# A change to a kernel

A Trainium2 kernel in raw Bass for eight cores. Each change is traced through the code before it is run; then its result is given, and at the end why.

## The inputs

From the reference program:

~~~python
D_MODEL = 1024
BATCH = 8
SEQ = 8192
DEPTH = 1
DEC_BATCH = 32
DEC_SEQ = 2048
PAST_LEN = 128
MIX_WIDTH = D_MODEL
W_A = MIX_WIDTH // 2
W_B = MIX_WIDTH - W_A
HEAD_DIM = 64
N_HEADS_A = W_A // HEAD_DIM
N_HEADS_B = W_B // HEAD_DIM
CONV_A = 3
CONV_B = 31
RMS_EPS = 1e-6
LN_EPS = 1e-5
IN_COLS = 4 * W_A + 3 * W_B
SPLITS = (W_A, 2 * W_A, 3 * W_A, 4 * W_A, 4 * W_A + W_B, 4 * W_A + 2 * W_B)
kernel_name = "hybrid_gated_conv_conformer_encoder"
def setup_inputs(seed: int = 0) -> dict:
    key = jax.random.key(seed)
    ks = jax.random.split(key, 16)
    f32 = jnp.float32
    D = D_MODEL
    x_prompt = jax.random.normal(ks[0], (BATCH, SEQ, D), f32)
    x_sample = jax.random.normal(ks[1], (DEC_BATCH, DEC_SEQ, D), f32)
    c_prompt = jax.random.normal(ks[2], (BATCH, D), f32)
    c_sample = jax.random.normal(ks[3], (DEC_BATCH, D), f32)
    norm_g = 1.0 + 0.02 * jax.random.normal(ks[4], (DEPTH, D), f32)
    w_ada = jax.random.normal(ks[5], (DEPTH, D, 3 * D), f32) * (D ** -0.5)
    b_ada = 0.02 * jax.random.normal(ks[6], (DEPTH, 3 * D), f32)
    w_in = jax.random.normal(ks[7], (DEPTH, D, IN_COLS), f32) * (D ** -0.5)
    conv_a_w = jax.random.normal(ks[8], (DEPTH, CONV_A, W_A), f32) * (CONV_A ** -0.5)
    conv_b_w = jax.random.normal(ks[9], (DEPTH, CONV_B, W_B), f32) * (CONV_B ** -0.5)
    conv_b_b = 0.02 * jax.random.normal(ks[10], (DEPTH, W_B), f32)
    ln_g = 1.0 + 0.02 * jax.random.normal(ks[11], (DEPTH, W_B), f32)
    ln_b = 0.02 * jax.random.normal(ks[12], (DEPTH, W_B), f32)
    w_out = jax.random.normal(ks[13], (DEPTH, MIX_WIDTH, D), f32) * (MIX_WIDTH ** -0.5)
    final_g = 1.0 + 0.02 * jax.random.normal(ks[14], (D,), f32)
    return {"x_prompt": x_prompt, "x_sample": x_sample, "c_prompt": c_prompt, "c_sample": c_sample,
            "norm_g": norm_g, "w_ada": w_ada, "b_ada": b_ada, "w_in": w_in,
            "conv_a_w": conv_a_w, "conv_b_w": conv_b_w, "conv_b_b": conv_b_b,
            "ln_g": ln_g, "ln_b": ln_b, "w_out": w_out, "final_g": final_g}
~~~

## The kernel

This version passes the check below. Parts that the changes do not touch are left out, as marked.

~~~python
import contextlib
import numpy as np
import concourse.bass as bass
import concourse.mybir as mybir
from concourse.bass_utils import run_bass_kernel_spmd
F32 = mybir.dt.float32
BF16 = mybir.dt.bfloat16
AF = mybir.ActivationFunctionType
ALU = mybir.AluOpType
D = 1024
NT = 512
INC = 3584
KB = 31
KA = 3
RMS_EPS = 1e-6
LN_EPS = 1e-5
N_CORES = 8
SEQ_WINS = (8, 2, 2, 2, 2)
PAD = 8
VW = NT + 2 * PAD
VN = 8 * VW
class Tracker:
    ENGINES = ("tensor", "vector", "scalar", "gpsimd", "sync")
# ... lines 24 to 38 left out
    def _sem(self, key):
        if key not in self.sems:
            self.nsem += 1
            self.sems[key] = self.stack.enter_context(self.nc.semaphore("sm%d" % self.nsem))
            self.count[key] = 0
        return self.sems[key]
    def _need(self, eng, evs):
        need = {}
        for ev in evs:
            if ev is None:
                continue
            k, v = ev
            if v > need.get(k, 0):
                need[k] = v
        for k, v in need.items():
            if self.waited[eng].get(k, 0) >= v:
                continue
            self.waited[eng][k] = v
            sem = self.sems[k]
            self.streams[eng].append(lambda e, sem=sem, v=v: e.wait_ge(sem, v))
    def _deps(self, eng, reads, writes):
        evs = []
        for b in reads:
            evs.append(self.lastw.get(b))
        for b in writes:
            evs.append(self.lastw.get(b))
            evs.extend(self.readers.get(b, ()))
        return evs
    def _touch(self, reads, writes):
        self.clock += 1
        for b in reads:
            self.touch[b] = self.clock
        for b in writes:
            self.touch[b] = self.clock
    def op(self, eng, fn, reads=(), writes=(), signal=True):
        self._touch(reads, writes)
        self._need(eng, self._deps(eng, reads, writes))
        self.pending[eng].append((tuple(reads), tuple(writes)))
        if signal:
            self.count[eng] += 1
            v = self.count[eng]
            sem = self.sems[eng]
            self.streams[eng].append(lambda e, fn=fn, sem=sem: fn(e).then_inc(sem, 1))
            ev = (eng, v)
            for rs, ws in self.pending[eng]:
                for b in rs:
                    self.readers.setdefault(b, []).append(ev)
                for b in ws:
                    self.lastw[b] = ev
                    self.readers[b] = []
            self.pending[eng] = []
        else:
            self.streams[eng].append(lambda e, fn=fn: fn(e))
    def dma(self, eng, fn, reads=(), writes=(), semkey=None):
        self._touch(reads, writes)
        self._sem(semkey)
        self._need(eng, self._deps(eng, reads, writes))
        self.count[semkey] += 16
        v = self.count[semkey]
        sem = self.sems[semkey]
        self.streams[eng].append(lambda e, fn=fn, sem=sem: fn(e).then_inc(sem, 16))
        ev = (semkey, v)
        for b in reads:
            self.readers.setdefault(b, []).append(ev)
        for b in writes:
            self.lastw[b] = ev
            self.readers[b] = []
        return ev
    def emit(self):
        with self.nc.Block() as block:
            for name in self.ENGINES:
                stream = self.streams[name]
                if not stream:
                    continue
                def body(e, stream=stream):
                    for f in stream:
                        f(e)
                getattr(block, name)(body)
class Ring:
    def __init__(self, name, bufs, tracker):
        self.name, self.bufs, self.t = name, bufs, tracker
        self.pinned = set()
    def next(self, pin=False):
        cands = [j for j in range(len(self.bufs)) if j not in self.pinned]
        j = min(cands, key=lambda j: self.t.touch.get((self.name, j), -1 + 0.001 * j))
        self.t.clock += 1
        self.t.touch[(self.name, j)] = self.t.clock
        if pin:
            self.pinned.add(j)
        return self.bufs[j], (self.name, j)
    def unpin(self, key):
        self.pinned.discard(key[1])
def build_nc(seq_wins=SEQ_WINS):
    nseq = len(seq_wins)
    nwin = sum(seq_wins)
    wseq, wfirst, wlast = [], [], []
    for s, n in enumerate(seq_wins):
        for t in range(n):
            wseq.append(s)
            wfirst.append(t == 0)
            wlast.append(t == n - 1)
    nc = bass.Bass("TRN2", target_bir_lowering=False, dynamic_dma_scratch_size=8192)
    x_d = nc.dram_tensor("x", [nwin * 2 * NT, D], F32, kind="ExternalInput").ap()
    cT_d = nc.dram_tensor("cT", [D, nseq], F32, kind="ExternalInput").ap()
    ng_d = nc.dram_tensor("ngT", [128, 8], F32, kind="ExternalInput").ap()
    wada_d = nc.dram_tensor("w_ada", [D, 3 * D], F32, kind="ExternalInput").ap()
    badaT_d = nc.dram_tensor("b_adaT", [128, 24], F32, kind="ExternalInput").ap()
    bgate_d = nc.dram_tensor("b_gate", [nseq, D], F32, kind="ExternalInput").ap()
    win_d = nc.dram_tensor("w_in", [D, INC], F32, kind="ExternalInput").ap()
    ca_d = nc.dram_tensor("caT", [128, 4 * KA], F32, kind="ExternalInput").ap()
    wsel_d = nc.dram_tensor("wsel", [128, 256], F32, kind="ExternalInput").ap()
    cbb_d = nc.dram_tensor("cbbT", [128, 8], F32, kind="ExternalInput").ap()
    lng_d = nc.dram_tensor("lngT", [128, 8], F32, kind="ExternalInput").ap()
    lnb_d = nc.dram_tensor("lnbT", [128, 8], F32, kind="ExternalInput").ap()
    wout_d = nc.dram_tensor("w_out", [D, D], F32, kind="ExternalInput").ap()
    fg_d = nc.dram_tensor("fg", [1, D], F32, kind="ExternalInput").ap()
    y_d = nc.dram_tensor("y", [nwin * 2 * NT, D], F32, kind="ExternalOutput").ap()
    gate_d = nc.dram_tensor("gate_scratch", [nseq, D], F32).ap()
    U_d = nc.dram_tensor("u_scratch", [nwin, 2, 4, 128, VW], BF16).ap()
    x4 = x_d.rearrange("(w m q) d -> w q m d", m=NT, q=2)
    y4 = y_d.rearrange("(w m q) d -> w q m d", m=NT, q=2)
    with contextlib.ExitStack() as st:
        def sb(name, shape, dt):
            return st.enter_context(nc.sbuf_tensor(name, shape, dt))
        def ps(name, shape, dt):
            return st.enter_context(nc.psum_tensor(name, shape, dt))
        T = Tracker(nc, st)
        w_in_sb = sb("w_in_sb", [128, 8, INC], BF16)
        w_out_sb = sb("w_out_sb", [128, 8, D], BF16)
        WC = sb("WC", [128, 128, 32], BF16)
# ... lines 169 to 171 left out
        rmask = sb("rmask", [128, 2], F32)
        identf = sb("identf", [128, 128], F32)
        mhalf = sb("mhalf", [128, 4], F32)
        dmy = sb("dmy", [128, 2], F32)
# ... lines 176 to 183 left out
        lnb = sb("lnb_sb", [128, 8], F32)
        gsT = sb("gsT", [128, 8, nseq], F32)
        shT = sb("shT", [128, 8, nseq], F32)
        fg_bc = sb("fg_bc", [128, D], F32)
        xs = sb("xs", [128, 4, D], BF16)
        hT2 = [sb("hT%d" % i, [128, 8, NT], BF16) for i in range(2)]
        UR = Ring("u", [sb("u%d" % i, [128, VW], BF16) for i in range(4)], T)
        t1 = [sb("t1%d" % i, [128, 4, NT + 2], BF16) for i in range(2)]
        ga = sb("ga", [128, 4, NT], BF16)
        gst = sb("gst", [128, 4, NT], BF16)
        yA = [sb("yA%d" % i, [128, 4, NT], BF16) for i in range(2)]
        yB = sb("yB", [128, 4, 2, NT], BF16)
        YP = sb("YP", [128, 8, NT], BF16)
# ... lines 197 to 205 left out
        XB = Ring("xb", [sb("xb%d" % i, [128, D], F32) for i in range(7)], T)
        TP = Ring("tp", [sb("tp%d" % i, [128, NT], F32) for i in range(6)], T)
        PB = Ring("pb", [ps("pb%d" % i, [128, NT], F32) for i in range(8)], T)
        VR = Ring("V", Vt, T)
        wsel = gst[:].rearrange("p j t -> p (j t)").bitcast(F32)[:, 0:256]
        GSK = [("gs", j) for j in range(4)]
        stage, VK = [], {}
        for name, t_, n in (("hT1", hT2[1], 2), ("w_out", w_out_sb, 4), ("WC", WC, 2), ("V0", Vt[0], 2), ("V1", Vt[1], 2),
                            ("yB", yB, 2), ("YP", YP, 2)):
            dims = " ".join("abc"[:len(t_.shape) - 1])
            f = t_[:].rearrange("p %s -> p (%s)" % (dims, dims)).bitcast(F32)
            VK[name] = [("vs", len(stage) + i) for i in range(n)]
            stage += [f[:, i * D:(i + 1) * D] for i in range(n)]
        VS = Ring("vs", stage, T)
        cur = {"eidx": 0}
        def small_load(t, d, key, eng="sync"):
            T.dma(eng, lambda e: e.dma_start(out=t, in_=d), writes=[key], semkey=("ld", key))
        small_load(cT_sb[:], cT_d.rearrange("(k p) s -> p k s", p=128), "cT")
        T.op("gpsimd", lambda e: e.memset(identf[:], 0.0), writes=["identf"])
        T.op("gpsimd", lambda e: e.affine_select(out=identf[:], in_=identf[:], compare_op=ALU.not_equal, fill=1.0,
                                                 base=0, pattern=[[-1, 128]], channel_multiplier=1),
             reads=["identf"], writes=["identf"])
        T.op("gpsimd", lambda e: e.memset(mhalf[:], -0.5), writes=["mhalf"])
        T.op("gpsimd", lambda e: e.memset(ones1[:], 1.0), writes=["ones1"])
# ... lines 230 to 233 left out
        for i in range(4):
            T.op("gpsimd", lambda e, i=i: e.memset(UR.bufs[i][:], 0.0), writes=[("u", i)])
        T.op("scalar", lambda e: e.activation(out=scT[:, :, 0:nseq], in_=cT_sb[:], func=AF.Silu), reads=["cT", "scT"], writes=["scT"])
        def consts():
            iv = identf[:].rearrange("p (x q) -> p q x", q=2)
            for q in range(2):
                T.op("vector", lambda e, q=q: e.tensor_reduce(out=rmask[:, q:q + 1], in_=iv[:, q, :], axis=mybir.AxisListType.X, op=ALU.add),
                     reads=["identf"], writes=[("rm", q)])
            for t, key, val in ((Bn, "Bn", -1.0 / 64), (Bm, "Bm", 1.0 / 64)):
                tv = t[:].rearrange("p (x q) -> p q x", q=2)
                T.op("vector", lambda e, t=t: e.memset(t[:], 0.0), writes=[key])
                for g in range(4):
                    rows = slice(32 * g, 32 * g + 32)
                    for q in range(2):
                        T.op("vector", lambda e, tv=tv, q=q, val=val, g=g, rows=rows: e.tensor_scalar(
                            out=tv[rows, q, 16 * g:16 * g + 16], in0=ones[rows, 0:16], scalar1=rmask[rows, q:q + 1],
                            scalar2=val, op0=ALU.mult, op1=ALU.mult),
                             reads=[("ga", 0), ("rm", q)], writes=[key])
        def build_conv_w():
            E16 = identf
            T.op("vector", lambda e: e.tensor_tensor(out=identf[:, 0:64], in0=identf[:, 0:64], in1=identf[:, 64:128], op=ALU.add),
                 reads=["identf"], writes=["identf"])
            T.op("vector", lambda e: e.tensor_reduce(out=identf[:, 64:80], in_=identf[:, 0:64].rearrange("p (c k) -> p c k", k=4),
                                                     axis=mybir.AxisListType.X, op=ALU.add), reads=["identf"], writes=["identf"])
            T.op("vector", lambda e: e.tensor_scalar(out=E16[:, 0:16], in0=E16[:, 64:80], scalar1=0.5, scalar2=None, op0=ALU.mult),
                 reads=["identf"], writes=["identf"])
            for n in range(4):
                out = WC[:, n * 32:(n + 1) * 32, :].rearrange("p n (c q) -> p n c q", q=2)
                in0 = E16[:, 0:16].unsqueeze(1).unsqueeze(3).to_broadcast([128, 32, 16, 2])
                in1 = wsel[:, n * 64:(n + 1) * 64].rearrange("p (n q) -> p n q", q=2).unsqueeze(2).to_broadcast([128, 32, 16, 2])
                T.op("vector" if n % 2 == 0 else "gpsimd", lambda e, out=out, in0=in0, in1=in1: e.tensor_tensor(
                    out=out, in0=in0, in1=in1, op=ALU.mult), reads=["identf"] + GSK, writes=[("WC", n)] + VK["WC"])
        def load_w(blk, kh, after=()):
            c = slice(blk * NT, (blk + 1) * NT)
            k0 = kh * 4
            T.dma("gpsimd", lambda e: e.dma_start(out=w_in_sb[:, k0:k0 + 4, c],
                                                  in_=win_d[k0 * 128:(k0 + 4) * 128, c].rearrange("(k p) c -> p k c", p=128)),
                  reads=list(after), writes=[("w_in", blk, kh)], semkey=("wl", blk, kh))
        a_bufs = {}
        def a_load(w, q, subs, after=()):
            for sub in subs:
                xbuf, xkey = XB.next(pin=True)
                T.dma("sync", lambda e, xbuf=xbuf, sub=sub: e.dma_start(out=xbuf[:], in_=x4[w, q, sub * 128:(sub + 1) * 128, :]),
                      reads=list(after), writes=[xkey], semkey=("xl",) + xkey)
                a_bufs[(q, sub)] = (xbuf, xkey)
        def a_square(q, sub):
            xbuf, xkey = a_bufs[(q, sub)]
            c = 4 * q + sub
            jb, jkey = TP.next()
            T.op("scalar", lambda e: e.activation(out=jb[:].bitcast(BF16), in_=xbuf[:], func=AF.Square, accum_out=ssA[:, c:c + 1]),
                 reads=[xkey], writes=[jkey, ("ssA", c)])
        def a_scale(q, half):
            k = 2 * q + half
            c = slice(2 * k, 2 * k + 2)
            T.op("vector", lambda e: e.tensor_scalar(out=msA[:, c], in0=ssA[:, c], scalar1=1.0 / D, scalar2=RMS_EPS, op0=ALU.mult, op1=ALU.add),
                 reads=[("ssA", 2 * k), ("ssA", 2 * k + 1)], writes=[("msA", k)])
            T.op("gpsimd", lambda e: e.tensor_tensor(out=rsA[:, c], in0=msA[:, c], in1=mhalf[:, 0:2], op=ALU.pow),
                 reads=[("msA", k), "mhalf"], writes=[("rsA", k)])
            for sub in (2 * half, 2 * half + 1):
                xbuf, xkey = a_bufs[(q, sub)]
                r = 4 * q + sub
                T.op("gpsimd", lambda e, xbuf=xbuf, sub=sub, r=r: e.tensor_scalar(out=xs[:, sub, :], in0=xbuf[:], scalar1=rsA[:, r:r + 1],
                                                                             scalar2=1.0, op0=ALU.mult, op1=ALU.mult),
                     reads=[xkey, ("rsA", k)], writes=[("xs", sub)])
                XB.unpin(xkey)
        def a_half(q, half):
            a_square(q, 2 * half)
            a_square(q, 2 * half + 1)
            a_scale(q, half)
        def a_transpose(q, eng="sync"):
            for kc in range(8):
                T._need(eng, [T.lastw.get(("hT", q, kc))] + T.readers.get(("hT", q, kc), []))
            if q == 1:
                T._need(eng, T._deps(eng, [], VK["hT1"]))
            for sub in range(4):
                T.dma(eng, lambda e, sub=sub: e.dma_start_transpose(out=hT2[q][:, :, sub * 128:(sub + 1) * 128], in_=xs[:, sub, :]),
                      reads=[("xs", sub)], writes=[("hTr", q, sub)], semkey=("tr", q, sub))
        def a_mod(w, q, kcs=range(8)):
            s = wseq[w]
            for kc in kcs:
                T.op("vector", lambda e, kc=kc: e.tensor_scalar(out=hT2[q][:, kc, :], in0=hT2[q][:, kc, :], scalar1=gsT[:, kc, s:s + 1],
                                                                scalar2=shT[:, kc, s:s + 1], op0=ALU.mult, op1=ALU.add),
                     reads=["gsT", "shT"] + [("hTr", q, b) for b in range(4)], writes=[("hT", q, kc)])
        def mod_load(kc, third, ring, pin=False):
            xbuf, xkey = ring.next(pin=pin)
            T.dma("sync", lambda e: e.dma_start(out=xbuf[:, :], in_=wada_d[kc * 128:(kc + 1) * 128, third * D:(third + 1) * D]),
                  writes=[xkey], semkey=("xl",) + xkey)
            return xbuf, xkey
        mbank, mbkey = PB.next(pin=True)
        def mod_mm(kc, third, buf):
            xbuf, xkey = buf
            for h in range(2):
                g = (1 - third) * 2 + h
                T.op("tensor", lambda e, h=h, g=g: e.matmul(
                    mbank[32 * g:32 * g + 32, :], lhsT=scT[:, kc, :], rhs=xbuf[:, h * NT:(h + 1) * NT],
                    start=(kc == 0), stop=(kc == 7), tile_position=(0, 32 * g)),
                    reads=["scT", xkey], writes=[mbkey], signal=(h == 1))
        def mod_finish():
            mbuf, mkey = XB.next(pin=True)
            T.op("vector", lambda e: e.tensor_copy(out=mbuf[:, 0:NT], in_=mbank[:]), reads=[mbkey], writes=[mkey])
            PB.unpin(mbkey)
            mt, mtkey = PB.next()
            for b in range(4):
                T.op("tensor", lambda e, b=b: e.transpose(out=mt[:, b * 128:(b + 1) * 128], in_=mbuf[:, b * 128:(b + 1) * 128], identity=identf[:]),
                     reads=[mkey, "identf"], writes=[mtkey], signal=(b == 3))
            mt5 = mt[:].rearrange("p (b t h c) -> p t h b c", b=4, t=2, h=2)
            for third, dst, dkey in ((1, gsT, "gsT"), (0, shT, "shT")):
                bias = badaT[:, third * 8:third * 8 + 8].rearrange("p (h b) -> p h b", h=2).unsqueeze(3).to_broadcast([128, 2, 4, nseq])
                T.op("vector", lambda e, third=third, dst=dst, bias=bias: e.tensor_tensor(
                    out=dst[:].rearrange("p (h b) s -> p h b s", h=2), in0=mt5[:, 1 - third, :, :, 0:nseq], in1=bias, op=ALU.add),
                    reads=[mtkey, "badaT"], writes=[dkey])
                if third == 1:
                    T.op("vector", lambda e: e.tensor_tensor(out=gsT[:], in0=gsT[:], in1=ngT[:].unsqueeze(2).to_broadcast([128, 8, nseq]), op=ALU.mult),
                         reads=["gsT", "ngT"], writes=["gsT"])
            XB.unpin(mkey)
        gate_st = {}
        def gate_load(kc):
            gate_st[kc] = mod_load(kc, 2, VS, pin=True)
        def gate_piece(kc):
            if kc == 0:
                gate_st["bank"] = PB.next(pin=True)
                gate_st["bias"] = TP.next(pin=True)
                bb, bk = gate_st["bias"]
                T._need("sync", T._deps("sync", [], [bk]))
                for q in range(4):
                    T.dma("sync", lambda e, q=q: e.dma_start(out=bb[32 * q:32 * q + nseq, 0:256], in_=bgate_d[:, q * 256:(q + 1) * 256]),
                          writes=[(bk, q)], semkey=("gb", q))
            bank, bkey = gate_st["bank"]
            xbuf, xkey = gate_st[kc]
            for q in range(4):
                T.op("tensor", lambda e, q=q: e.matmul(
                    bank[32 * q:32 * q + 32, 0:256], lhsT=scT[:, kc, :], rhs=xbuf[:, q * 256:(q + 1) * 256],
                    start=(kc == 0), stop=(kc == 7), tile_position=(0, 32 * q)),
                    reads=["scT", xkey], writes=[bkey], signal=(q == 3))
            VS.unpin(xkey)
            if kc == 7:
                bb, bk = gate_st["bias"]
                for q in range(4):
                    T.op("vector", lambda e, q=q: e.tensor_tensor(out=bb[32 * q:32 * q + nseq, 0:256], in0=bank[32 * q:32 * q + nseq, 0:256],
                                                                  in1=bb[32 * q:32 * q + nseq, 0:256], op=ALU.add),
                         reads=[bkey, (bk, q)], writes=[(bk, q)])
                    T.dma("sync", lambda e, q=q: e.dma_start(out=gate_d[:, q * 256:(q + 1) * 256], in_=bb[32 * q:32 * q + nseq, 0:256]),
                          reads=[(bk, q)], writes=[("gate_d", q)], semkey=("st_gate", q))
                T.readers.setdefault(bk, []).extend(ev for q in range(4) for ev in T.readers[(bk, q)])
                TP.unpin(bk)
                PB.unpin(bkey)
        wst = {}
        def wout_gate(s):
            wst["g"] = XB.next(pin=True)
            gbuf, gkey = wst["g"]
            T.dma("sync", lambda e: e.dma_start(out=gbuf[:], in_=gate_d[s:s + 1, :].partition_broadcast(128)),
                  reads=[("gate_d", q) for q in range(4)], writes=[gkey], semkey=("xl",) + gkey)
        def wout_load(kc):
            wst[kc] = XB.next(pin=True)
            buf, key = wst[kc]
            T.dma("sync", lambda e: e.dma_start(out=buf[:], in_=wout_d[kc * 128:(kc + 1) * 128, :]),
                  writes=[key], semkey=("xl",) + key)
        def wout_mul(kc):
            if kc == 0:
                T._need("gpsimd", T._deps("gpsimd", [], VK["w_out"]))
            gbuf, gkey = wst["g"]
            buf, key = wst.pop(kc)
            T.op("gpsimd", lambda e: e.tensor_tensor(out=w_out_sb[:, kc, :], in0=buf[:], in1=gbuf[:], op=ALU.mult),
                 reads=[gkey, key], writes=[("w_out", kc)])
            XB.unpin(key)
            if kc == 7:
                XB.unpin(gkey)
        def mm1(q, col0):
            bank, bkey = PB.next()
            blk = col0 // NT
            for kc in range(8):
                T.op("tensor", lambda e, bank=bank, kc=kc: e.matmul(bank[:], lhsT=w_in_sb[:, kc, col0:col0 + 128], rhs=hT2[q][:, kc, :],
                                                                    start=(kc == 0), stop=(kc == 7)),
                     reads=[("w_in", blk, kc // 4), ("hT", q, kc)], writes=[bkey], signal=(kc == 7))
            return bank, bkey
        def act_to(t, tkey, bank, bkey, func, scale=1.0):
            T.op("scalar", lambda e: e.activation(out=t[:], in_=bank[:], func=func, scale=scale), reads=[bkey], writes=[tkey])
        def mul_to(dst, dkey, t, tkey, bank, bkey):
            T.op("vector", lambda e: e.tensor_tensor(out=dst, in0=bank[:], in1=t[:], op=ALU.mult), reads=[tkey, bkey], writes=[dkey])
        held = {}
        def first_of(kind, w, q, j):
            blk, func, scale = {"glu": (5, AF.Tanh, 0.5), "a1": (0, AF.Copy, 1.0), "a2": (3, AF.Silu, 1.0)}[kind]
            bank, bkey = mm1(q, blk * NT + j * 128)
            t, tkey = TP.next(pin=True)
            act_to(t, tkey, bank, bkey, func, scale)
            held[(kind, j)] = (t, tkey)
        def second_of(kind, w, q, j):
            blk = {"glu": 4, "a1": 2, "a2": 1}[kind]
            bank, bkey = mm1(q, blk * NT + j * 128)
            t, tkey = held.pop((kind, j))
            if kind == "glu":
                ub, ukey = UR.next()
                T.op("vector", lambda e: e.scalar_tensor_tensor(out=ub[:, PAD:PAD + NT], in0=t[:], scalar=1.0, in1=bank[:], op0=ALU.add, op1=ALU.mult),
                     reads=[tkey, bkey], writes=[ukey])
                lo, hi = 0 if wfirst[w] else PAD, VW if wlast[w] else PAD + NT
                T.dma("sync", lambda e: e.dma_start(out=u_rows(w, q, j, lo, hi - lo), in_=ub[:, lo:hi]),
                      reads=[ukey], writes=[("U", q, j, w)], semkey=("uw",) + ukey)
                sides = ([] if wfirst[w] else [(w - 1, PAD + NT, PAD)]) + ([] if wlast[w] else [(w + 1, 0, NT)])
                if len(sides) == 2:
                    dst = u_rows(w - 1, q, j, PAD + NT, PAD)
                    dst = bass.AP(dst.tensor, dst.offset, [[VW, 128], [2 * 8 * 128 * VW - PAD - NT, 2], [1, PAD]])
                    src = ub[:].rearrange("p (a t) -> p a t", t=PAD)[:, 1:NT // PAD + 1:NT // PAD - 1, :]
                    T.dma("sync", lambda e: e.dma_start(out=dst, in_=src),
                          reads=[ukey], writes=[("Uh", q, j, w)], semkey=("uh",) + ukey)
                else:
                    for ww, c, m in sides:
                        T.dma("sync", lambda e, ww=ww, c=c, m=m: e.dma_start(out=u_rows(ww, q, j, c, PAD), in_=ub[:, m:m + PAD]),
                              reads=[ukey], writes=[("Uh", q, j, w)], semkey=("uh",) + ukey)
            elif kind == "a1":
                mul_to(t1[q][:, j, q:q + NT], ("t1", q, j), t, tkey, bank, bkey)
            else:
                mul_to(ga[:, j, :], ("ga", j), t, tkey, bank, bkey)
            TP.unpin(tkey)
        def u_rows(w, q, j, c, n):
            return U_d[w, 1 - q, j, :, c:c + n]
        def zb(q, j):
            bank, bkey = mm1(q, 3072 + j * 128)
            T.op("scalar", lambda e: e.activation(out=gst[:, j, :], in_=bank[:], func=AF.Silu), reads=[bkey], writes=[("gs", j)])
        def g_move(q):
            T._need("sync", T._deps("sync", [], VK["YP"]))
            for h in range(2):
                T.dma("sync", lambda e, h=h: e.dma_start(out=YP[q::2, h::2, :], in_=gst[64 * h:64 * h + 64, :, :]),
                      reads=GSK, writes=[("yp", u, q) for u in range(h, 8, 2)], semkey=("gm", q, h))
        def t1_halo(w):
            keys = [("t1", 1, j) for j in range(4)]
            if wfirst[w]:
                T.op("gpsimd", lambda e: e.memset(t1[1][:, :, 0:1], 0.0), writes=keys)
            else:
                T.op("gpsimd", lambda e: e.tensor_copy(out=t1[1][:, :, 0:1], in_=t1[1][:, :, NT:NT + 1]), reads=keys, writes=keys)
        def conv_a(w, q, j):
            E, O = t1[0], t1[1]
            if q == 0:
                terms = (O[:, j, 0:NT], E[:, j, 0:NT], O[:, j, 1:NT + 1])
            else:
                terms = (E[:, j, 0:NT], O[:, j, 1:NT + 1], E[:, j, 1:NT + 1])
            acc, akey = TP.next()
            keys = [("t1", 0, j), ("t1", 1, j), "caT"]
            T.op("vector", lambda e: e.tensor_scalar(out=acc[:], in0=terms[0], scalar1=caT[:, j * KA:j * KA + 1], scalar2=None, op0=ALU.mult),
                 reads=keys, writes=[akey])
            for k in (1, 2):
                T.op("vector", lambda e, k=k: e.scalar_tensor_tensor(out=acc[:], in0=terms[k], scalar=caT[:, j * KA + k:j * KA + k + 1],
                                                                     in1=acc[:], op0=ALU.mult, op1=ALU.add),
                     reads=keys + [akey], writes=[akey])
            if q == 1 and not wlast[w]:
                T.op("gpsimd", lambda e: e.tensor_copy(out=accl[:, j:j + 1], in_=acc[:, NT - 1:NT]), reads=[akey], writes=[("accl", j)])
            yt, yk = out_y["yA"][q]
            T.op("vector", lambda e: e.tensor_tensor(out=yt[:, j, :], in0=acc[:], in1=ga[:, j, :], op=ALU.mult),
                 reads=[akey, ("ga", j)], writes=[yk(j)])
        def patch(p):
            if wlast[p]:
                return
            cv = caT[:].rearrange("p (j k) -> p j k", k=KA)[:, :, 2]
            T.op("vector", lambda e: e.tensor_tensor(out=ptmp[:], in0=t1[0][:, :, 0], in1=cv, op=ALU.mult),
                 reads=[("t1", 0, j) for j in range(4)] + ["caT"], writes=["ptmp"])
            T.op("vector", lambda e: e.tensor_tensor(out=ptmp[:], in0=ptmp[:], in1=accl[:], op=ALU.add),
                 reads=["ptmp"] + [("accl", j) for j in range(4)], writes=["ptmp"])
            T.op("vector", lambda e: e.tensor_tensor(out=yA[1][:, :, NT - 1], in0=ptmp[:], in1=ga[:, :, NT - 1], op=ALU.mult),
                 reads=["ptmp"] + [("ga", j) for j in range(4)], writes=[("yA", 1, j) for j in range(4)])
        vst, cst = {}, {}
        out_y = {"yB": (yB, "yB"), "yA": [(yA[0], lambda j: ("yA", 0, j)), (yA[1], lambda j: ("yA", 1, j))]}
        def vread(p, j):
            buf, key = VR.next(pin=True)
            vst[(p, j)] = (buf, key)
            T._need("sync", T._deps("sync", [], VK["V%d" % key[1]]))
            for par in range(2):
                q = 1 - par
                deps = [("U", q, j, p)] + ([] if wfirst[p] else [("Uh", q, j, p - 1)]) + ([] if wlast[p] else [("Uh", q, j, p + 1)])
                src = U_d[p, par, j]
                src = bass.AP(src.tensor, src.offset + par, [[VN, 16], [1, 4], [1, VN - 4]])
                T.dma("sync", lambda e, par=par, src=src: e.dma_start(
                    out=buf[64 * par:64 * par + 64, :, :].rearrange("p g t -> p (g t)")[:, 0:VN - 4], in_=src),
                    reads=deps, writes=[(key, par)], semkey=("vl", key, par))
# ... lines 506 to 522 left out
        def add4(us):
            a, b, c, d = [cst[u][2:] for u in us]
            for (x, xk), (y, yk) in ((a, b), (c, d), (a, c)):
                T.op("vector", lambda e, x=x, y=y: e.tensor_tensor(out=x[:], in0=x[:], in1=y[:], op=ALU.add), reads=[xk, yk], writes=[xk])
        def quad(hh):
            return range(4 * hh, 4 * hh + 4)
        def conv_mean(hh):
            vv, vvkey = cst[4 * hh][2:]
            mb, mbk = PB.next()
            T.op("tensor", lambda e: e.matmul(mb[:], lhsT=Bn[:], rhs=vv[:], start=True, stop=True), reads=["Bn", vvkey], writes=[mbk])
            m, mkey = TP.next(pin=True)
            T.op("scalar", lambda e: e.activation(out=m[:], in_=mb[:], func=AF.Copy), reads=[mbk], writes=[mkey])
            cst[("m", hh)] = (m, mkey)
        def ln_center(hh):
            m, mkey = cst.pop(("m", hh))
            for u in quad(hh):
                bank, bkey, vv, vvkey = cst[u]
                T.op("vector", lambda e, bank=bank, u=u: e.scalar_tensor_tensor(out=bank[:], in0=bank[:], scalar=cbb[:, u:u + 1], in1=m[:],
                                                                               op0=ALU.add, op1=ALU.add),
                     reads=[bkey, mkey, "cbb"], writes=[bkey])
                T.op("scalar", lambda e, bank=bank, vv=vv: e.activation(out=vv[:], in_=bank[:], func=AF.Square), reads=[bkey], writes=[vvkey])
            TP.unpin(mkey)
        def ln_var(hh):
            vv, vvkey = cst[4 * hh][2:]
            vb, vbkey = PB.next(pin=True)
            T.op("tensor", lambda e: e.matmul(vb[:], lhsT=Bm[:], rhs=vv[:], start=True, stop=True), reads=["Bm", vvkey], writes=[vbkey])
            for u in quad(hh):
                sqr.unpin(cst[u][3])
            cst[("v", hh)] = (vb, vbkey)
        def ln_act(hh):
            vb, vbkey = cst.pop(("v", hh))
            r, rkey = TP.next(pin=True)
            T.op("scalar", lambda e: e.activation(out=dmy[:, 0:1], in_=ones1[:, 0:1], func=AF.Ln), reads=["ones1"], writes=["dmy0"])
            T.op("scalar", lambda e: e.activation(out=vb[:], in_=vb[:], func=AF.Ln, bias=LN_EPS, scale=1.0), reads=[vbkey], writes=[vbkey])
            T.op("scalar", lambda e: e.activation(out=r[:], in_=vb[:], func=AF.Exp, scale=-0.5), reads=[vbkey], writes=[rkey])
            PB.unpin(vbkey)
            T.op("scalar", lambda e: e.activation(out=dmy[:, 1:2], in_=mhalf[:, 0:1], func=AF.Silu), reads=["mhalf"], writes=["dmy1"])
            cst[("r", hh)] = (r, rkey)
# ... lines 561 to 575 left out
        def y_move(hh, yb):
            T._need("sync", T._deps("sync", [], VK["yB"]))
            yt, yk = yb
            for q in range(2):
                for h in range(2):
                    us = (4 * hh + h, 4 * hh + h + 2)
                    T.dma("sync", lambda e, q=q, h=h: e.dma_start(out=yt[64 * h:64 * h + 64, 2 * hh:2 * hh + 2, q, :],
                                                                  in_=YP[q::2, 4 * hh + h:4 * hh + 4:2, :]),
                          reads=[("yp", u, q) for u in us], writes=[(yk, 2 * hh, q, h), (yk, 2 * hh + 1, q, h)], semkey=("ym", hh, q, h))
        d_bufs = {}
        def d_load(p, q, subs):
            for sub in subs:
                xbuf, xkey = XB.next(pin=True)
                T.dma("sync", lambda e, xbuf=xbuf, sub=sub: e.dma_start(out=xbuf[:], in_=x4[p, q, sub * 128:(sub + 1) * 128, :]),
                      writes=[xkey], semkey=("xl",) + xkey)
                d_bufs[(p, q, sub)] = (xbuf, xkey)
        fin, todo = [], []
        def stage_d(p, q, lead=5, hooks=None, ys=None):
# ... lines 594 to 611 left out
            for n in range(8):
# ... lines 613 to 626 left out
                if hooks and n in hooks:
                    hooks[n]()
        def d_square(xbuf, xkey, p, q, sub):
            c = cur["eidx"] % 8
            cur["eidx"] += 1
            jb, jkey = TP.next()
            T.op("scalar", lambda e: e.activation(out=jb[:].bitcast(BF16), in_=xbuf[:], func=AF.Square, accum_out=ssE[:, c:c + 1]),
                 reads=[xkey], writes=[jkey, ("ssE", c)])
            fin.append((xbuf, xkey, p, q, sub, c))
            todo.append(c)
        def d_prep():
            if not todo:
                return
            c = todo.pop(0)
            T.op("vector", lambda e: e.tensor_scalar(out=msE[:, c:c + 1], in0=ssE[:, c:c + 1], scalar1=1.0 / D, scalar2=RMS_EPS,
                                                     op0=ALU.mult, op1=ALU.add), reads=[("ssE", c)], writes=[("msE", c)])
            T.op("gpsimd", lambda e: e.tensor_tensor(out=rsE[:, c:c + 1], in0=msE[:, c:c + 1], in1=mhalf[:, 0:1], op=ALU.pow),
                 reads=[("msE", c), "mhalf"], writes=[("rsE", c)])
        def d_finish():
            xbuf, xkey, p, q, sub, c = fin.pop(0)
            if c in todo:
                d_prep()
            T.op("vector", lambda e: e.scalar_tensor_tensor(out=xbuf[:], in0=xbuf[:], scalar=rsE[:, c:c + 1], in1=fg_bc[:],
                                                            op0=ALU.mult, op1=ALU.mult),
                 reads=[xkey, ("rsE", c), "fg_bc"], writes=[xkey])
            T.dma("sync", lambda e: e.dma_start(out=y4[p, q, sub * 128:(sub + 1) * 128, :], in_=xbuf[:]),
                  reads=[xkey], writes=[("ydram", xkey[1])], semkey=("xst", xkey[1]))
            XB.unpin(xkey)
        def seq(*fs):
            def run():
                for f in fs:
                    f()
            return run
        def conv4(p, hh):
            for u in quad(hh):
                conv_b(p, u)
        def fin2(hh, i):
            ln_fin((4 * hh + 2 * i, 4 * hh + 2 * i + 1))
        def norm_hooks(hh, h, mid, post):
            add(mid, h + 1, lambda: add4(quad(hh)))
            add(mid, h + 2, lambda: conv_mean(hh))
            add(mid, h + 2, lambda: ln_center(hh))
            add(mid, h + 3, lambda: add4(quad(hh)))
            add(mid, h + 4, lambda: ln_var(hh), lambda: ln_act(hh))
            add(mid, h + 5, lambda: fin2(hh, 0))
            add(post, h + 5, lambda: fin2(hh, 1))
        def steps(lst, mid, post):
            for h, (f, g) in lst:
                f()
                for k in mid.get(h, ()):
                    k()
                g()
                for k in post.get(h, ()):
                    k()
        def pairs(kind, w, q, h0):
            return [(h0 + j, (lambda j=j: first_of(kind, w, q, j), lambda j=j: second_of(kind, w, q, j))) for j in range(4)]
        def zpairs(q, h0):
            return [(h0 + i, (lambda i=i: zb(q, 2 * i), lambda i=i: zb(q, 2 * i + 1))) for i in range(2)]
        def add(d, h, *fs):
            d.setdefault(h, []).extend(fs)
        def finish_one():
            d_prep()
            if fin:
                d_finish()
        def rows_even(post, w):
            if w + 1 < nwin:
                n = w + 1
                for i in range(4):
                    add(post, 5 + 3 * i if w else 12 + i, lambda i=i: a_load(n, 0, (i,)))
                    add(post, 9 + 3 * i if w else 17 + i, lambda i=i: a_square(0, i))
                add(post, 12 if w else 18, lambda: a_scale(0, 0))
                add(post, 18 if w else 20, lambda: a_scale(0, 1))
                add(post, 21, lambda: a_transpose(0))
        def rows_odd(post, w):
            if w + 1 < nwin:
                n = w + 1
                add(post, 22, lambda: a_load(n, 1, (2, 3)))
                add(post, 24, lambda: a_half(1, 0))
                add(post, 25, lambda: a_half(1, 1), lambda: a_mod(n, 0, range(4)))
                add(post, 26, lambda: a_mod(n, 0, range(4, 8)))
                add(post, 27, lambda: a_transpose(1))
        def conv_hooks(p, mid, post):
            yb = out_y["yB"]
            add(post, 4, lambda: vread(p, 0))
            add(post, 5, lambda: vread(p, 1))
            for hh, h in enumerate((8, 14)):
                add(post, h, lambda hh=hh: conv4(p, hh))
                if hh == 0:
                    add(post, h, lambda: vread(p, 2), lambda: vread(p, 3))
                norm_hooks(hh, h, mid, post)
                add(post, h + 6, lambda hh=hh: y_move(hh, yb))
        def head(w, post):
            p = w - 1
            add(post, 0, lambda: a_mod(w, 1, range(4)))
            add(post, 1, lambda: a_mod(w, 1, range(4, 8)))
            for j in range(4):
                add(post, j, finish_one)
                add(post, (3, 5, 6, 7)[j], lambda j=j: conv_a(p, 1, j))
            if wfirst[p]:
                add(post, 6, lambda: wout_gate(wseq[p]))
                for kc in range(8):
                    add(post, 6 + kc, lambda kc=kc: wout_load(kc))
                    add(post, 8 + kc, lambda kc=kc: wout_mul(kc))
            add(post, 11, lambda: t1_halo(w), lambda: patch(p))
        def sixteen(w):
            ge, go = pairs("glu", w, 0, 0), pairs("glu", w, 1, 0)
            glu = ge[:3] + go[:2] + ge[3:] + go[2:]
            return [(h, f) for h, (_, f) in enumerate(glu)] + pairs("a1", w, 0, 8) + pairs("a1", w, 1, 12)
        def period(w):
            p = w - 1
# ... lines 737 to 757 left out
        def period_last(w):
# ... lines 759 to 761 left out
            head(w, post)
            T._need("sync", T._deps("sync", [], [("xs", i) for i in range(4)]))
            T._need("vector", T._deps("vector", [], [("xs", i) for i in range(4)]))
            XB.bufs.append(xs[:, 2:4, :].rearrange("p s d -> p (s d)").bitcast(F32))
            def last_y():
                ye = xs[:, 0:2, :].rearrange("p s (j t) -> p (s j) t", t=NT)
                out_y["yB"] = (hT2[0][:].rearrange("p (j q) t -> p j q t", q=2), "yBl")
                out_y["yA"] = [(ye, lambda j: ("yAl", j)), (gst, lambda j: ("gs", j))]
            def free_h():
                T._need("sync", T._deps("sync", [], [("hT", 0, k) for k in range(8)]))
            add(post, 14, lambda: vread(w, 0), lambda: vread(w, 1))
            add(post, 17, lambda: d_load(p, 0, (0, 1)))
            add(post, 18, lambda: d_load(p, 0, (2, 3)))
            for j in range(4):
                add(post, 17 + j, lambda j=j: conv_a(w, 0, j))
            add(post, 20, lambda: conv4(w, 0), lambda: vread(w, 2), lambda: vread(w, 3))
            add(post, 21, lambda: g_move(0))
            add(mid, 22, lambda: add4(quad(0)))
            add(mid, 23, lambda: conv_mean(0), lambda: ln_center(0))
            add(post, 24, lambda: g_move(1))
            steps(sixteen(w), mid, post)
            y_p = dict(out_y)
            last_y()
            steps(pairs("a2", w, 0, 16), mid, post)
            a2o = pairs("a2", w, 1, 22)
            steps(zpairs(0, 20) + a2o[:1] + zpairs(1, 23), mid, post)
            stage_d(p, 0, lead=2, hooks={0: lambda: add4(quad(0)), 3: seq(lambda: ln_var(0), lambda: ln_act(0)),
                                         5: lambda: fin2(0, 0), 7: lambda: fin2(0, 1)}, ys=y_p)
            mid, post = {}, {}
            d_load(p, 1, (0, 1))
            add(post, 23, lambda: conv4(w, 1), finish_one)
            add(mid, 24, lambda: add4(quad(1)))
            add(post, 24, finish_one, lambda: conv_mean(1), lambda: ln_center(1), lambda: d_load(p, 1, (2, 3)))
            add(post, 25, free_h, lambda: y_move(0, out_y["yB"]))
            steps(a2o[1:], mid, post)
            stage_d(p, 1, lead=2, hooks={0: lambda: add4(quad(1)), 2: seq(lambda: ln_var(1), lambda: ln_act(1)),
                                         3: seq(lambda: fin2(1, 0), lambda: conv_a(w, 1, 0)),
                                         4: seq(lambda: fin2(1, 1), lambda: y_move(1, out_y["yB"]), lambda: d_load(w, 0, (0, 1)), lambda: conv_a(w, 1, 1)),
                                         5: lambda: conv_a(w, 1, 2), 7: lambda: conv_a(w, 1, 3)}, ys=y_p)
            while len(fin) > 1:
                d_finish()
            d_load(w, 0, (2, 3))
            stage_d(w, 0, lead=8, hooks={3: lambda: d_load(w, 1, (0, 1)), 5: lambda: d_load(w, 1, (2, 3))})
            while len(fin) > 1:
                d_finish()
            stage_d(w, 1)
            while fin:
                d_finish()
        def start():
            a_load(0, 0, range(4))
            order = [(kc, third) for kc in range(8) for third in (1, 0)]
            bufs = [mod_load(kc, third, VS, pin=True) for kc, third in order]
            a_half(0, 0)
            a_half(0, 1)
            a_load(0, 1, range(4))
            for t, d, key in [(badaT[:], badaT_d, "badaT"), (ngT[:], ng_d, "ngT"), (caT[:], ca_d, "caT"),
                              (cbb[:], cbb_d, "cbb"), (lng[:], lng_d, "lng"), (lnb[:], lnb_d, "lnb")]:
                small_load(t, d, key, "scalar")
            T.dma("scalar", lambda e: e.dma_start(out=wsel, in_=wsel_d), writes=GSK, semkey="ld_wsel")
            a_transpose(0, "scalar")
            T.op("vector", lambda e: e.tensor_scalar(out=badaT[:, 8:16], in0=badaT[:, 8:16], scalar1=1.0, scalar2=None, op0=ALU.add),
                 reads=["badaT"], writes=["badaT"])
            consts()
            wk = [(blk, kh) for blk in (5, 4, 0, 2, 3, 1, 6) for kh in range(2)]
            for blk, kh in wk[:4]:
                load_w(blk, kh, after=[bufs[11][1]] if (blk, kh) == (5, 0) else [])
            for (kc, third), b in zip(order, bufs):
                mod_mm(kc, third, b)
                VS.unpin(b[1])
            VS.pinned.update(i for name in ("hT1", "WC") for _, i in VK[name])
            mod_finish()
            a_mod(0, 0)
            a_half(1, 0)
            a_half(1, 1)
            a_transpose(1, "scalar")
            for i, (blk, kh) in enumerate(wk[4:]):
                load_w(blk, kh, after=[("hTr", 1, b) for b in range(4)] if i == 0 else [])
        def pairs0(kind, w, q, h0):
            fs = [(first_of, j) for j in range(4)] + [(second_of, j) for j in range(4)]
            out = []
            for i in range(4):
                (f, a), (g, b) = fs[2 * i], fs[2 * i + 1]
                out.append((h0 + i, (lambda f=f, a=a: f(kind, w, q, a), lambda g=g, b=b: g(kind, w, q, b))))
            return out
        def period0():
            mid, post = {}, {}
            add(post, 2, lambda: a_mod(0, 1))
            for kc in range(8):
                add(post, 4 + kc // 2, lambda kc=kc: gate_load(kc))
                add(post, 12 + kc, lambda kc=kc: gate_piece(kc))
            add(post, 8, build_conv_w)
            add(post, 9, lambda: T.dma("sync", lambda e: e.dma_start(out=fg_bc[:], in_=fg_d.partition_broadcast(128)),
                                       writes=["fg_bc"], semkey="ld_fg"))
            add(post, 11, lambda: t1_halo(0))
            for j in range(4):
                add(post, 20 + j, lambda j=j: conv_a(0, 0, j))
            rows_even(post, 0)
            add(post, 17, lambda: a_load(1, 1, (0, 1, 2)))
            add(post, 21, lambda: g_move(0), lambda: a_load(1, 1, (3,)))
            for i in range(4):
                add(post, 22 + i, lambda i=i: a_square(1, i))
            add(post, 23, lambda: a_scale(1, 0), lambda: a_mod(1, 0, range(4)))
            add(post, 25, lambda: a_scale(1, 1), lambda: a_mod(1, 0, range(4, 8)))
            add(post, 27, lambda: g_move(1), lambda: a_transpose(1))
            steps(pairs0("glu", 0, 0, 0) + pairs0("glu", 0, 1, 4) + pairs0("a1", 0, 0, 8) + pairs0("a1", 0, 1, 12)
                  + pairs0("a2", 0, 0, 16) + zpairs(0, 20) + pairs("a2", 0, 1, 22) + zpairs(1, 26), mid, post)
        start()
        period0()
        for w in range(1, nwin):
            if w < nwin - 1:
                period(w)
            else:
                period_last(w)
        while fin:
            d_finish()
        T._need("sync", [(k, v) for k, v in T.count.items() if isinstance(k, tuple) and k[0] == "xst"])
        T.emit()
    return nc
def _core_inputs(k, x_prompt, x_sample, c_prompt, c_sample, shared):
    xs4 = x_sample[4 * k:4 * k + 4].reshape(-1, D)
    x = np.concatenate([x_prompt[k], xs4], axis=0)
    cT = np.ascontiguousarray(np.concatenate([c_prompt[k][None], c_sample[4 * k:4 * k + 4]], axis=0).T)
    m = {"x": np.ascontiguousarray(x, dtype=np.float32), "cT": cT.astype(np.float32)}
    m.update(shared)
    return m
def _wsel(w):
    wp = np.concatenate([w, np.zeros((1, w.shape[1]), np.float32)], axis=0)
    out = np.empty((2, 16, 4, 32, 4, 2), np.float32)
    for par in range(2):
        for kap in range(4):
            for s in range(4):
                for q in range(2):
                    tap = 8 * s + 2 * kap + par - q
                    out[par, :, kap, :, s, q] = wp[tap if 0 <= tap < KB else KB].reshape(32, 16).T
    return np.ascontiguousarray(out.reshape(128, 256))
def _cols(w):
    p = np.arange(512)
    j, c, g = p // 128, (p % 128) // 8, p % 8
    perm = _heads()[128 * j + 64 * (g // 4) + 16 * (g % 4) + c]
    return np.concatenate([w[:, :2048], w[:, 2048:2560][:, perm], w[:, 2560:3072][:, perm], w[:, 3072:][:, _heads()]], axis=1)
def _heads():
    n = np.arange(512)
    u, g, c = n // 64, (n % 64) // 16, n % 16
    return 64 * (4 * (u // 4) + g) + 16 * (u % 4) + c
def _unit(v):
    return np.repeat(v[_heads()].reshape(8, 64).T, 2, axis=0)
# ... lines 908 to 941 left out
~~~

## The check

Each version is built for the chip and then run in the instruction-level simulator with its race detector on. The run must end, and the outputs must be finite and agree with the reference within bounds. A version can fail by a data race, a semaphore race, a deadlock, NaN or inf, wrong values, a read of memory that it has not written, or a refusal by the build. The simulator fills memory that was never written with NaN and refuses most reads of bytes that still belong to an earlier tile.

## Change 1, to the kernel above

~~~diff
--- before.py
+++ after.py
@@ -308,6 +308,38 @@
             for sub in range(4):
                 T.dma(eng, lambda e, sub=sub: e.dma_start_transpose(out=hT2[q][:, :, sub * 128:(sub + 1) * 128], in_=xs[:, sub, :]),
                       reads=[("xs", sub)], writes=[("hTr", q, sub)], semkey=("tr", q, sub))
+        identb = yA[0][:, 0, 0:128]
+        tbanks = {}
+        def pe_transpose(q, subs):
+            for sub in subs:
+                for kc in range(8):
+                    if kc // 2 not in tbanks:
+                        tbanks[kc // 2] = PB.next(pin=True)
+                    bank, bkey = tbanks[kc // 2]
+                    bv = bank[:].bitcast(BF16)
+                    c = (kc % 2) * NT + sub * 128
+                    T.op("tensor", lambda e, bv=bv, c=c, kc=kc, sub=sub: e.transpose(
+                        out=bv[:, c:c + 128], in_=xs[:, sub, kc * 128:(kc + 1) * 128], identity=identb),
+                        reads=[("xs", sub), ("yA", 0, 0)], writes=[bkey], signal=(kc == 7))
+        def pe_mod(q):
+            s = wseq[0]
+            if q == 1:
+                for eng in ("vector", "scalar"):
+                    T._need(eng, T._deps(eng, [], VK["hT1"]))
+            for kc in range(8):
+                bank, bkey = tbanks[kc // 2]
+                src = bank[:].bitcast(BF16)[:, (kc % 2) * NT:(kc % 2 + 1) * NT]
+                keys = ["gsT", "shT"] + [tbanks[i][1] for i in range(4)]
+                if kc % 2 == 0:
+                    T.op("vector", lambda e, kc=kc, src=src: e.tensor_scalar(out=hT2[q][:, kc, :], in0=src, scalar1=gsT[:, kc, s:s + 1],
+                                                                             scalar2=shT[:, kc, s:s + 1], op0=ALU.mult, op1=ALU.add),
+                         reads=keys, writes=[("hT", q, kc)])
+                else:
+                    T.op("scalar", lambda e, kc=kc, src=src: e.activation(out=hT2[q][:, kc, :], in_=src, func=AF.Identity,
+                                                                          scale=gsT[:, kc, s:s + 1], bias=shT[:, kc, s:s + 1]),
+                         reads=keys, writes=[("hT", q, kc)])
+            for i in range(4):
+                PB.unpin(tbanks.pop(i)[1])
         def a_mod(w, q, kcs=range(8)):
             s = wseq[w]
             for kc in kcs:
@@ -818,24 +850,25 @@
                               (cbb[:], cbb_d, "cbb"), (lng[:], lng_d, "lng"), (lnb[:], lnb_d, "lnb")]:
                 small_load(t, d, key, "scalar")
             T.dma("scalar", lambda e: e.dma_start(out=wsel, in_=wsel_d), writes=GSK, semkey="ld_wsel")
-            a_transpose(0, "scalar")
+            T.op("vector", lambda e: e.tensor_copy(out=identb, in_=identf[:]), reads=["identf"], writes=[("yA", 0, 0)])
             T.op("vector", lambda e: e.tensor_scalar(out=badaT[:, 8:16], in0=badaT[:, 8:16], scalar1=1.0, scalar2=None, op0=ALU.add),
                  reads=["badaT"], writes=["badaT"])
             consts()
             wk = [(blk, kh) for blk in (5, 4, 0, 2, 3, 1, 6) for kh in range(2)]
             for blk, kh in wk[:4]:
                 load_w(blk, kh, after=[bufs[11][1]] if (blk, kh) == (5, 0) else [])
-            for (kc, third), b in zip(order, bufs):
+            for i, ((kc, third), b) in enumerate(zip(order, bufs)):
                 mod_mm(kc, third, b)
                 VS.unpin(b[1])
+                if i in (3, 5, 7, 9):
+                    pe_transpose(0, (i // 2 - 1,))
             VS.pinned.update(i for name in ("hT1", "WC") for _, i in VK[name])
             mod_finish()
-            a_mod(0, 0)
+            pe_mod(0)
             a_half(1, 0)
             a_half(1, 1)
-            a_transpose(1, "scalar")
-            for i, (blk, kh) in enumerate(wk[4:]):
-                load_w(blk, kh, after=[("hTr", 1, b) for b in range(4)] if i == 0 else [])
+            for blk, kh in wk[4:]:
+                load_w(blk, kh)
         def pairs0(kind, w, q, h0):
             fs = [(first_of, j) for j in range(4)] + [(second_of, j) for j in range(4)]
             out = []
@@ -845,10 +878,11 @@
             return out
         def period0():
             mid, post = {}, {}
-            add(post, 2, lambda: a_mod(0, 1))
+            add(post, 2, lambda: pe_transpose(1, (0, 1)))
+            add(post, 3, lambda: pe_transpose(1, (2, 3)), lambda: pe_mod(1))
             for kc in range(8):
-                add(post, 4 + kc // 2, lambda kc=kc: gate_load(kc))
-                add(post, 12 + kc, lambda kc=kc: gate_piece(kc))
+                add(post, 9 + kc // 2, lambda kc=kc: gate_load(kc))
+                add(post, 16 + kc, lambda kc=kc: gate_piece(kc))
             add(post, 8, build_conv_w)
             add(post, 9, lambda: T.dma("sync", lambda e: e.dma_start(out=fg_bc[:], in_=fg_d.partition_broadcast(128)),
                                        writes=["fg_bc"], semkey="ld_fg"))
~~~

### Trace

1. The diff, hunk by hunk.
- Hunk 1 adds `identb = yA[0][:, 0, 0:128]` (bf16, key `("yA",0,0)`), `pe_transpose` (TensorE transposes of `xs` into four pinned `PB` banks viewed as bf16) and `pe_mod` (VectorE and ScalarE read those banks and write `hT2[q]`, keys `("hT",q,kc)`).
- Hunk 2, `start`: `a_transpose(0,"scalar")` becomes a VectorE copy `identf`→`identb`. `pe_transpose(0, …)` is interleaved with `mod_mm`. `a_mod(0,0)` becomes `pe_mod(0)`. `a_transpose(1,"scalar")` and the `after=hTr` of `load_w` are removed.
- Hunk 3, `period0`: `a_mod(0,1)` becomes `pe_transpose(1, …)` at posts 2 and 3 plus `pe_mod(1)`. `gate_load` moves to posts 9–12 and `gate_piece` to posts 16–23.

2. Operands and geometry. A bank is `[128,512]` fp32, which is `[128,1024]` bf16. With `c = (kc % 2)*NT + sub*128`: kc=0, sub=0 gives columns 0:128 of bank 0; kc=3, sub=2 gives 768:896 of bank 1; kc=7, sub=3 gives 896:1024 of bank 3. All are inside 2 KiB.
- The Trainium skill, "PSUM — Partial Sum Buffer", states that a transpose writes the input dtype uncast and writes 2-byte elements in aligned pairs. Each run here starts on a 4-byte boundary with even length 128, so each element lands at its own address.
- `in_` and `identity` are both bf16 in SBUF. VectorE takes one PSUM tensor and two fp32 pointer scalars. ScalarE takes fp32 pointer scale and bias. These operands are legal.

3. Is `identb` written before its first read? The copy reads `"identf"`, so it waits on the GpSimd `affine_select`, and writes `("yA",0,0)`. The transposes read that key and wait on the VectorE count.
- The first overwrite is `conv_a(0,0,0)` at post 20, with `writes=[yk(j)]` = `("yA",0,0)`. It waits on the readers, the last being the kc=7 signal at post 3.
- `build_conv_w` alters `identf` at post 8 and waits on the readers of `"identf"`, which include the copy. The identity is sound on both sides.

4. The `pe_transpose(0)` trips. i=3,5,7,9 give `i//2-1` = 0,1,2,3, so all four subs are covered.
- Banks: `mbank` is pinned as j=0. The four `PB.next(pin=True)` calls take j=1..4 at i=3. `mod_finish` unpins 0 and takes an untouched bank, j=5.
- The `mod_mm` accumulation stays in bank 0, and the transposes clear bits only in banks 1–4, so the group is undisturbed.
- `signal=(kc == 7)` flushes `pending`, so all four bank keys get `lastw` at that event, and `pending` is empty when the next `mod_mm` starts.
- `a_half(1,0)` rewrites `("xs",sub)` after waiting on those readers.

5. The `pe_mod` trips. `keys` holds `gsT`, `shT` and all four bank keys, under `reads` only.
- kc=0, VectorE: reads bank `tbanks[0]`, bytes 0–1023, all 128 partitions. It waits on `lastw` of `gsT`, `shT` (VectorE counts from `mod_finish`) and the banks (TensorE).
- kc=1, ScalarE: reads the same bank `tbanks[0]`, bytes 1024–2047, all 128 partitions. It waits on the same `lastw` events.
- kc=2/3, 4/5 and 6/7 pair up the same way on banks 1, 2 and 3.

Does anything order kc=1 after kc=0? In `_deps`, `for b in reads: evs.append(self.lastw.get(b))` adds only the last writer. Readers are collected only under `for b in writes`. The written keys `("hT",q,0)` and `("hT",q,1)` differ, and for q=0 neither has history. ScalarE's wait on VectorE reaches only the `shT` add, which precedes the kc=0 op.

Both engines are therefore released by the same event, the last VectorE op of `mod_finish`, and read one bank in all four quadrants with no semaphore between them.

6. Is a read beside a read a fault? The Trainium skill, "PSUM — Partial Sum Buffer", states that any two of TensorE, ScalarE and VectorE on one bank × quadrant at once raise `PSUM_COLLISION`. That includes ScalarE-read with VectorE-read, and it holds for disjoint columns of the bank. Its rule is to guard by bank × quadrant, not by address. The check counts a PSUM bank conflict as a data race.

For comparison, `ln_center` has VectorE declare `writes=[bkey]` before ScalarE reads `bkey`, so those two engines are serialised by a wait. `pe_mod` has no such declaration. Four unordered pairs exist in `pe_mod(0)`, and four more in `pe_mod(1)`.

7. Aliases on `hT2[1]`. For q=1 both engines wait on `_deps(eng, [], VK["hT1"])`, keys `("vs",0)` and `("vs",1)`, whose readers are `mod_mm` for i=0,1. Those slots are pinned after the loop and are not handed out again. `hT2[0]` has no alias. This closes at the `T._need` line.

8. Later reuse of `hT`. `mm1` reads `("hT",q,kc)` and waits on whichever engine wrote it. `a_transpose(0)` at post 21 waits on `lastw` and readers of all eight keys. `a_mod(1,0)` at posts 23 and 25 reads `hTr` written at post 21. The missing `hTr` events of window 0 come back as `None` and are skipped by `_need`.

9. Removed waits.
- The old `a_transpose` blocks waited on `xs` writers and on `VK["hT1"]`. Steps 4 and 7 replace both.
- The `after=hTr` on `load_w` protected no shared bytes: `w_in_sb` is outside the staging list, and each load has its own semaphore `("wl",blk,kh)`.
- The remaining DMA transposes all issue from `"sync"`, a single stream.

10. PSUM and `TP` counts in `period0`.
- Posts 2–3 pin four banks. Step 3's two `mm1` calls use the other four, each released by a signalled reader. `PB.unpin` follows `pe_mod(1)`, and later `mm1` writes wait on the readers of both engines.
- `TP`: `gate_piece(0)` now pins the bias from post 16 to post 23. `pairs0("a2")` pins two tiles in step 16 and two in step 17, so five of six are pinned at the peak and `a_square(0,0)` at post 17 takes the sixth. `cands` is never empty.

11. The gate staging ring. `stage` indices: hT1 0–1, w_out 2–5, WC 6–7, V0 8–9, V1 10–11, yB 12–13, YP 14–15. Slots 0, 1, 6 and 7 are pinned. Touch order follows `mod_mm`, so the eight loads take 2,3,4,5,8,9,10,11.
- YP slots stay unused, so `g_move(0)` at post 21 meets no pending gate data.
- The V and w_out slots are released by post 23. `vread` and `wout_mul(0)` wait through `VK`.
- `gate_d` is stored at post 23, before `wout_gate` in the next period.
- `period`, `conv_b`, `stage_d` and parts of the setup are left out and are not relied on.

12. Weighing. Steps 2–4 and 7–11 close. The open fault is in steps 5 and 6: VectorE and ScalarE read the same PSUM bank and quadrants in `pe_mod(0)` with nothing ordering them. The missing order is structural on every schedule, and it is met in `start`, before any output is produced. The bytes read are disjoint and both accesses are reads, so the remaining uncertainty is whether the detector reports the pair at bank granularity. The check names bank conflicts, so the forecast is a data race on `tbanks[0]` between kc=0 and kc=1.

Verdict before the run: it fails with a data race (chance of passing: 14 in 100).

### Result

The version failed with a data race.

~~~text
PsumBankConflict: PSUM bank conflict (core 0): Activation READ(pb1) and the earlier DVE READ(pb1) both use PSUM bank 1, partitions 0-31, and nothing orders them: the earlier instruction is DVE instruction #30 and engine Activation is only synchronized with DVE instructions through #29.
Prior Instruction I-14421 : DVE TensorScalarPtr out=[dt.bfloat16@hT0_set:[[4096, 128], [1, 512]]] in=[dt.bfloat16@pb1_set:[[1024, 128], [1, 512]], dt.float32@gsT_set:[[40, 128], [1, 1]], dt.float32@shT_set:[[40, 128], [1, 1]]] op0=AluOpType.mult reverse0=False op1=AluOpType.add reverse1=False apply_transpose=False is_tensor_scalar_addr=False is_scalar_tensor_tensor=False is_tensor_tensor_scan=False negate_second_output=False  update:S[sm2]++1
Current Instruction I-19351 : ACT Activation out=[dt.bfloat16@hT0_set+512:[[4096, 128], [1, 512]]] in=[dt.bfloat16@pb1_set+512:[[1024, 128], [1, 512]], dt.float32@shT_set+5:[[40, 128], [1, 1]], dt.float32@gsT_set+5:[[40, 128], [1, 1]], 0] func=ActivationFunctionType.Identity  update:S[sm3]++1
~~~

## Trying a fix

Steps 5 and 6 found this fault: DVE #30, columns from 0, and the Activation read at +512 share pb1, while Activation is synchronized through #29 only. A repair must order each pair or use one engine per bank and quadrant; choosing by `kc // 2` keeps both engines working.

~~~diff
--- before.py
+++ after.py
@@ -331,5 +331,5 @@
                 src = bank[:].bitcast(BF16)[:, (kc % 2) * NT:(kc % 2 + 1) * NT]
                 keys = ["gsT", "shT"] + [tbanks[i][1] for i in range(4)]
-                if kc % 2 == 0:
+                if (kc // 2) % 2 == 0:
                     T.op("vector", lambda e, kc=kc, src=src: e.tensor_scalar(out=hT2[q][:, kc, :], in0=src, scalar1=gsT[:, kc, s:s + 1],
                                                                              scalar2=shT[:, kc, s:s + 1], op0=ALU.mult, op1=ALU.add),
~~~

VectorE now takes kc 0, 1, 4, 5 and ScalarE kc 2, 3, 6, 7, so no bank is read by both in either `pe_mod` call. Later TensorE writes still wait for the readers, and `mm1` follows each `hT` writer. No ring count or space changes. The first failure came early, so a second fault may be hidden in the moved gate loads or in the left-out lines; the traced waits make that the smaller risk. Chance of passing: 87 in 100.

The patched version passed the check.

The run confirms that choosing the engine by `kc // 2` removes the conflict and that no other fault shows in the simulator; the patched version was not run on a chip. It cures the fault, with no wait added. VectorE and ScalarE still take four kc each, so only their sharing of a bank is given up. Listing the bank keys under `writes` in `pe_mod` would also order the reads, at the price of serialising the two engines.

## Why change 1 failed

The deciding rule is in the Trainium skill, "PSUM — Partial Sum Buffer": two engines on one bank and quadrant at once collide, reads and disjoint columns included. A chip would be harmed: when the reads overlap it raises `PSUM_COLLISION` and colliding readers mostly get wrong data (not run on a chip). Before the change the DMA transposes wrote SBUF and `a_mod` ran on VectorE alone, so this stage put no two engines on a bank.

The trace in hindsight. Steps 5 and 6 decided it, and step 12 named the exact pair. Step 12's "The check names bank conflicts" is false: the printed check lists a data race and names no bank conflict, so step 6's "counts a PSUM bank conflict as a data race" had no support there, though the result bears it out. Step 7's "`hT2[0]` has no alias" is also false: `last_y` maps `out_y["yB"]` onto `hT2[0]` in `period_last`, behind the waits of `free_h`; this has no part in the fault.

The message settles step 12's doubt: the detector reports a read beside a read at bank granularity. No second fault was named; the simulator pass of the patched version agrees with what steps 2–4 and 8–11 concluded.

Steps 4, 10 and 11 took the `Tracker.__init__` state and the shapes of `Vt` on trust, so step 11's "not relied on" says too much of the setup. Its `wout_gate` order needs only that `period0()` runs before the loop over `w`, which is printed.

To carry over. When a change splits the evacuation of PSUM between VectorE and ScalarE, list for each bank and quadrant which engines read it, and see that a wait orders any two of them. A tracker that orders reads only after writers leaves two engines that both read one bank and quadrant unordered, even on disjoint columns, unless another wait orders them.
